# A change to a kernel

A Trainium2 kernel in raw Bass. Each change is traced through the code before it is run; then its result is given, and at the end why.

## The inputs

From the reference program:

~~~python
D_MODEL = 1024
BATCH = 1
SEQ = 512
DEPTH = 2
DEC_BATCH = 8
DEC_SEQ = 8
PAST_LEN = 256
PAGE_SIZE = 128
POOL_WIDTH = D_MODEL // 4
POOL_WINDOWS = (2, 4, 8, 16)
POOL_GROUP_W = POOL_WIDTH // len(POOL_WINDOWS)
POOL_KEEP = max(POOL_WINDOWS) - 1
GMLP_WIDTH = D_MODEL // 4
GMLP_GROUPS = 4
GMLP_GROUP_W = GMLP_WIDTH // GMLP_GROUPS
CHUNK = 128
N_HEADS = 8
HEAD_DIM = 64
N_KV_HEADS = 2
GQA = N_HEADS // N_KV_HEADS
NSA_WIDTH = N_HEADS * HEAD_DIM
ROT_DIM = HEAD_DIM // 4
ROPE_THETA = 500000.0
CMP_LEN = 32
CMP_STRIDE = 16
CMP_HIDDEN = 2 * HEAD_DIM
SEL_LEN = 64
SEL_TOPN = 16
WINDOW = 512
Q_BLOCK = 128
N_EXPERTS = 16
N_EXPERT_GROUPS = 4
EXPERTS_PER_GROUP = N_EXPERTS // N_EXPERT_GROUPS
TOP_K = 2
D_EXPERT = D_MODEL // 4
DN_ALPHA = (2 * DEPTH) ** 0.25
DN_BETA = (8 * DEPTH) ** -0.25
LN_EPS = 1e-5
NEG_INF = -1e30
FORCE = 1e9
IN_SPLITS = (POOL_WIDTH, GMLP_WIDTH, GMLP_WIDTH, NSA_WIDTH, 6 * N_KV_HEADS * HEAD_DIM, 3 * N_HEADS, 3 * D_MODEL)
~~~

## The kernel

This version passes the check below. Parts that the changes do not touch are left out, as marked.

~~~python
from contextlib import ExitStack
import numpy as np
import concourse.bass as bass
from concourse import mybir
F32 = mybir.dt.float32
F32R = mybir.dt.float32r
I32 = mybir.dt.int32
BF16 = mybir.dt.bfloat16
ALU = mybir.AluOpType
ACT = mybir.ActivationFunctionType
AX = mybir.AxisListType
D, SEQ, L = 1024, 512, 2
B, TS, PAST, PAGE = 8, 8, 256, 128
NS = B * TS
TOK = SEQ + NS
KT_D = D // 128
NT = SEQ // 128
TILES = [128] * NT + [NS]
NTT = len(TILES)
WIN = (2, 4, 8, 16)
KEEP = 15
HD, NH, NKV, GQA = 64, 8, 2, 4
CL, CS = 32, 16
HID = 128
E, EG, FE = 16, 4, 256
N_POOL = B * (PAST // PAGE) * 5 // 4
ALPHA = (2 * L) ** 0.25
EPS = 1e-5
NEG = -1e30
Q0, KV0, A0, V0, G0, TM = 0, 512, 1280, 1536, 1792, 1816
NCH = 4
CW = TM // NCH
# ... lines 33 to 38 left out
MAXCH = 24
SLOTS = MAXCH * 128
# ... lines 41 to 45 left out
               ("chunk", 32), ("gm", 128), ("gms", 64), ("blk", 4), ("rowhead", 4), ("mhalf", NTT), ("gsel", 256), ("lane", 128), ("row1", 1), ("tile128", 2 * NTT),
# ... lines 47 to 57 left out
def constants():
# ... lines 59 to 87 left out
    for w in WIN:
# ... lines 89 to 92 left out
        sb, sr = np.arange(B * KEEP) // KEEP, np.arange(B * KEEP) % KEEP - KEEP
# ... lines 94 to 107 left out
    put("chunk", np.tile(np.arange(32), (128, 1)))
# ... lines 109 to 111 left out
    put("rowhead", (r % 32 // 8)[:, None] == np.arange(4)[None])
    put("mhalf", np.full((128, NTT), -0.5))
    put("lane", np.tile(r, (128, 1)))
# ... lines 115 to 121 stand in the diff
    gs = np.zeros((64, 2, 128))
    for g in range(2):
        for p in range(128):
# ... lines 125 to 130 stand in the diff
    def after(self, ins):
# ... lines 132 to 154 stand in the diff
        k.x = sb("x", [128, NTT, D])
        k.xT, k.xT_low = two_types(nc, ctx, "xT", [128, KT_D, TOK])
        k.oT, k.oT_low = two_types(nc, ctx, "oT", [128, KT_D, TOK])
        k.pt = sb("page_ids", [1, B * PAST // PAGE], I32)
        k.mk = sb("mask16", [128, 6 * 128], BF16)
        k.rk = sb("count16", [128, 2, 128], BF16)
        k.wr = sb("w_router", [128, KT_D, E])
# ... lines 162 to 180 stand in the diff
                k.KT = sp("KT", [128, 2, SEQ])
                k.KTs = sp("KT_sample", [128, 2, NS])
# ... lines 183 to 189 left out
                k.s = {n: k.small[:, lo:hi] for n, (lo, hi) in _S.items()}
# ... lines 191 to 197 stand in the diff
            k.w_hi, k.w_lo = sem("gate_up_high"), sem("gate_up_low")
            merge(k)
            experts(k)
            nums = [s.num for s in k.sems]
# ... lines 202 to 223 stand in the diff
    pages_in, const_in, pages_sorted = sem("cmp_pages_in"), sem("constants_in"), sem("cmp_pages_sorted")
    pe_in = sem("cmp_pe_in")
    unit_done, z_done, z_out = sem("z_unit_done"), sem("z_done"), sem("z_out")
    z_cleared, x_restored = sem("z_cleared"), sem("xT_restored")
    roped, t_done, t_out = sem("roped"), sem("t_done"), sem("t_out")
# ... lines 229 to 233 left out
    d_done, d_out, mix_done, mix_out, y_done, y_out = (sem("pool_d_done"), sem("pool_d_out"), sem("mix_done"),
# ... lines 235 to 242 left out
                                           sem("cmp_prob_ready"))
# ... lines 244 to 263 stand in the diff
            spool = se("pool_state", [128, 256])
            pe_rows = se("pe_rows", [128, 2, CL // 2])
            pages = [k.qT[:, :, :].rearrange("p i s -> p (i s)").rearrange("p (h v t) -> p h v t", h=NKV, v=2),
# ... lines 267 to 274 stand in the diff
            u1 = se("u1", [128, 4, UW])
        dT = k.oT[:, 0:2, :]
        spare = k.oT[:, 4:8, :].rearrange("p a t -> p (a t)")
        bx, bt, hid = (spare[:, n * 4 * NB:(n + 1) * 4 * NB].rearrange("p (n m) -> p n m", n=4) for n in range(3))
# ... lines 279 to 285 stand in the diff
            cp = sl("cmp_probs", [128, NT, NH, 32])
# ... lines 287 to 289 left out
        block = ctx.enter_context(nc.Block())
# ... lines 291 to 295 left out
        TH = TOK // 2
# ... lines 297 to 316 left out
        def columns(n):
            kind, t, i, br = units[n]
# ... lines 319 to 327 left out
        @block.sync
        def _(sp):
            for u in range(NU):
# ... lines 331 to 345 stand in the diff
            sp.dma_start(io["o_pool_s"][l, :, 0:KEEP - TS, :], io["state_pool"][l, :, TS:KEEP, :]).then_inc(k.stored, 16)
            sp.wait_ge(roped, 2)
            for n, (op, os) in enumerate([("o_cmp_p", "o_cmp_s"), ("o_sel_p", "o_sel_s"), ("o_win_p", None)]):
                cols = slice(KV0 + 256 * n, KV0 + 256 * (n + 1))
                sp.dma_start(io[op][l].rearrange("(i p) c -> p i c", p=128), k.z[:, 0:NT, cols]).then_inc(k.stored, 16)
                if os:
                    sp.dma_start(io[os][l], k.z[0:NS, NT, cols]).then_inc(k.stored, 16)
                else:
                    for b in range(B):
                        sp.dma_start(io["o_win_s"][l, b, PAST - TS:PAST, :],
                                       k.z[b * TS:(b + 1) * TS, NT, cols]).then_inc(k.stored, 16)
            sp.wait_ge(z_out, NRES)
            sp.dma_start(io["o_pool_p"][l], k.z[128 - KEEP:128, NT - 1, A0:A0 + 256]).then_inc(k.stored, 16)
            for b in range(B):
                sp.dma_start(io["o_pool_s"][l, b, KEEP - TS:KEEP, :],
                               k.z[b * TS:(b + 1) * TS, NT, A0:A0 + 256]).then_inc(k.stored, 16)
            sp.wait_ge(vn_ready, 1)
            sp.dma_start(io["o_gmlp_s"][l], vn[0:NS, NT, :]).then_inc(vn_stored, 16)
# ... lines 364 to 373 stand in the diff
            pool.memset(k.z[64:128, NT, :], 0.0).then_inc(z_cleared, 1)
            pool.wait_ge(z_cleared, 1)
# ... lines 376 to 381 stand in the diff
                pool.dma_start(pages[j // 8][:, :, :, at:at + PAGE // 2], io["cmp_pages"][l, page]).then_inc(pages_in, 16)
            pool.wait_ge(const_in, 16)
            for q in range(4):
                unit_ended(pool, NU - 4 + q)
                ks = slice(2 * q, 2 * q + 2)
                pool.tensor_tensor(k.xT[:, ks, :], k.xT_low[:, ks, :].bitcast(F32),
                                   xh[:, ks, :].bitcast(F32), ALU.add).then_inc(x_restored, 1)
            pool.wait_ge(stat_ready, 1)
            k.pool.after(pool.tensor_scalar(rs[:, :], mv[:, :, 1], EPS, None, ALU.add))
            pool.tensor_tensor(rs[:, :], rs[:, :], c["mhalf"], ALU.pow).then_inc(rstd_ready, 1)
        def project_tensor(pe):
# ... lines 393 to 396 left out
            for u in range(NU):
                chunk, q = u // 4, u % 4
# ... lines 399 to 657 left out
        @block.tensor
        def _(pe):
            project_tensor(pe)
# ... lines 661 to 675 stand in the diff
                    if n == "u":
                        dst, rows, cols = uT[:, r // 2, r % 2 * TH:(r % 2 + 1) * TH], 128, TH
                    else:
                        dst, rows, cols = k.z[0:TILES[r], r, n * CW:(n + 1) * CW], TILES[r], CW
                    act.copy(dst, ps[0:rows, res % 8, 0:cols]).then_inc(z_out, 1)
            def sort_pages(part):
                if part == 0:
                    act.wait_ge(pages_in, 16 * NPAGES)
                if part < 4:
# ... lines 685 to 687 left out
                    act.copy(dst, src).then_inc(pages_sorted, 1)
# ... lines 689 to 752 left out
            def copies(n):
                kind, t, i, br = units[n]
                if kind == "cs":
                    return
                for h in range(NKV):
                    act.wait_ge(pt_done, 2 * nth_t[n] + h + 1)
                    if kind == "cmp":
                        act.copy(PTc[:, h, :], ps[:, 4 + h, :]).then_inc(pt_out, 1)
                        continue
                    v = nth_value[n]
                    if v >= 2:
                        act.wait_ge(av_done, v - 1)
                    w = {"kv": (t + 1) * 128, "scmp": 128, "skv": 256}[kind]
                    last = act.copy(PT[:, v % 2, h, 0:w], ps[:, 4 + h, 0:w])
                    if kind == "skv":
                        last = act.copy(PT[0:NS, v % 2, h, 256:384], ps[0:NS, 4 + h, 256:384])
                    last.then_inc(pt_out, 1)
# ... lines 770 to 789 left out
        def _(act):
            project_scalar(act)
            mix_scalar(act)
            attend_scalar(act)
        def project_vector(dve):
            def rope(base, n, step):
# ... lines 796 to 804 left out
                dve.tensor_tensor(half(0), t[0], t[1], ALU.subtract)
                return dve.tensor_tensor(half(8), t[2], t[3], ALU.add)
            def rest(low, src, high):
# ... lines 808 to 814 stand in the diff
                rest(wl[:, u % RING, 0:width[u]], w32[:, u % RING, 0:width[u]],
                     wh[:, u % HRING, 0:width[u]]).then_inc(w_lo, 1)
# ... lines 817 to 1000 left out
        def _(dve):
            project_vector(dve)
            mix_vector(dve)
            attend_vector(dve)
STATIC = 14
RING_E = 3
PIECES = 4
PW = 4096 // PIECES
EARLY = 3
class Norm:
    def __init__(self, k, name, row, eps, ctx):
        self.k, self.eps = k, eps
        sem = k.sem
        self.summed, self.rstd_ready = sem(name + "_stats"), sem(name + "_rstd")
# ... lines 1015 to 1024 stand in the diff
        eng.dma_start(self.vec[:, :, :], src).then_inc(self.vec_in, 16)
    def half_stats(self, dve, i, h):
        k, rows = self.k, TILES[i]
        return dve.bn_stats(self.st[0:rows, i, h, :], k.x[0:rows, i, h * 512:(h + 1) * 512])
    def spread(self, dve, i):
        k, rows = self.k, TILES[i]
# ... lines 1031 to 1034 left out
        rows = TILES[i]
# ... lines 1036 to 1039 left out
        k, rows = self.k, TILES[i]
# ... lines 1041 to 1043 left out
        for cols in halves:
# ... lines 1045 to 1048 left out
        for h, cols in enumerate(halves):
# ... lines 1050 to 1053 left out
    def transposes(self, pe, i):
        k, rows = self.k, TILES[i]
        if i:
            pe.wait_ge(self.t_out, i)
        for kk in range(KT_D):
            if kk % 4 == 0:
                pe.wait_ge(self.ready, 2 * i + kk // 4 + 1)
            last = pe.transpose(k.ps[:, 6 + kk // 4, kk % 4 * 128:kk % 4 * 128 + rows],
                                k.x[0:rows, i, kk * 128:(kk + 1) * 128], k.ident[0:rows, 0:rows])
        last.then_inc(self.t_done, 1)
    def copies(self, act, i):
        k, rows = self.k, TILES[i]
        act.wait_ge(self.t_done, i + 1)
        for h in range(2):
            last = act.copy(k.xT[:, 4 * h:4 * h + 4, i * 128:i * 128 + rows],
                            k.ps[:, 6 + h, :].rearrange("p (a t) -> p a t", a=4)[:, :, 0:rows])
        last.then_inc(self.t_out, 1)
def merge(k):
    nc, io, l, ps = k.nc, k.io, k.layer, k.ps
    sem = k.sem
    RING, HRING = 4, 3
    HALF = D // 2
    w_in, wo_in = [sem(f"w_in{n}") for n in range(RING)], [sem(f"wo_in{n}") for n in range(4)]
    x_hi, x_lo, w_hi, w_lo = sem("x_high_ready"), sem("x_low_ready"), sem("w_high_ready"), sem("w_low_ready")
    m_hi, m_lo, wo_hi, wo_lo = sem("merged_high"), sem("merged_low"), sem("wo_high"), sem("wo_low")
# ... lines 1079 to 1087 stand in the diff
        tg = sb("tanh_gate", [128, 2, TOK])
        part = sb("branch_part", [128, TOK])
# ... lines 1090 to 1096 left out
        norm = Norm(k, "ln1", 0, 4 * EPS, ctx)
        block = ctx.enter_context(nc.Block())
        TILE_OF = ((0, 1), (2, 3), (4, 5, 6, 7))
        TH = TOK // 2
# ... lines 1101 to 1107 left out
        def _(sp):
            for u in range(NU):
                if u >= RING:
                    sp.wait_ge(unit_done, u - RING + 1)
                dst = w32[:, u % RING, 0:width[u]]
                if u < NG_:
                    sp.dma_start(dst, io["wm"][l, u // 3, :, UNIT_AT[u % 3]:UNIT_AT[u % 3 + 1]]).then_inc(w_in[u % RING], 16)
                else:
                    kk = 2 * (u - NG_)
                    sp.dma_start(dst.rearrange("p (k n) -> p k n", k=2), io["wo"][l, :, kk:kk + 2, 0:HALF]
                                 ).then_inc(w_in[u % RING], 16)
            sp.wait_ge(unit_done, NG_)
            for q in range(4):
                sp.dma_start(wo32[:, 2 * q:2 * q + 2, :], io["wo"][l, :, 2 * q:2 * q + 2, HALF:D]).then_inc(wo_in[q], 16)
            norm.load(sp)
            sp.wait_ge(unit_done, NU)
            for n in range(RING_E):
                sp.dma_start(k.gu[:, n, :], io["we"][l, n, :, 0:4096]).then_inc(k.gu_in[n], 16)
                if n < 2:
                    sp.dma_start(k.dw[:, n, :], io["we"][l, n, :, 4096:6144]).then_inc(k.dw_in[n], 16)
# ... lines 1128 to 1133 stand in the diff
                pe.matmul(out, w[0], x[0], start=first, stop=False)
                pe.matmul(out, w[0], x[1], start=False, stop=False)
# ... lines 1136 to 1138 left out
            for u in range(NG_):
# ... lines 1140 to 1150 left out
                ks = TILE_OF[b]
# ... lines 1152 to 1309 left out
        def _(pool):
            for i in range(NTT):
                norm.rstd(pool, i)
class Chunk:
    def __init__(self, n, slot, side, half, nth):
        self.n, self.slot, self.side, self.half, self.nth = n, slot, side, half, nth
def fixed_chunk(c):
    return Chunk(c, c % RING_E, c % 2, c // 2, c // RING_E + 1)
# ... lines 1318 to 1320 left out
def experts(k):
    nc, io, l, ps, c = k.nc, k.io, k.layer, k.ps, k.c
    sem = k.sem
    ex_ready, sel_ready, rank_done = sem("exp_ready"), sem("choice_ready"), sem("rank_done")
    plan_ready, ex_clear = sem("plan_ready"), sem("exp_cleared")
    lanes_ready, table_done, table_ready = sem("lanes_ready"), sem("slot_table_done"), sem("slot_table_ready")
    gu_in, dw_in, w_hi, w_lo = k.gu_in, k.dw_in, k.w_hi, k.w_lo
    gu, guL, guH, dw = k.gu, k.guL, k.guH, k.dw
    idx_ready, x_in = sem("idx_ready"), [sem("rows_in_a"), sem("rows_in_b")]
    xt_done, xt_hi, xt_lo = sem("rowsT_done"), sem("rowsT_high"), sem("rowsT_low")
    gu_done, tanh_ready, silu_ready, h_ready = sem("gate_up_done"), sem("gate_tanh_ready"), sem("silu_ready"), sem("hidden_ready")
    ht_done, ht_out, dn_done, y_out = sem("hiddenT_done"), sem("hiddenT_out"), sem("down_done"), sem("y_out")
# ... lines 1333 to 1349 stand in the diff
            idx = [sb("row_idx_a", [128, 1], I32), sb("row_idx_b", [128, 1], I32)]
            odx = [sb("out_idx_a", [128, 1], I32), sb("out_idx_b", [128, 1], I32)]
            xg = [sb("rows_a", [128, D]), sb("rows_b", [128, D])]
            xTH, xTL = sb("rowsT_high", [128, KT_D, 128], F32R), sb("rowsT_low", [128, KT_D, 128], F32R)
# ... lines 1354 to 1364 stand in the diff
                best2, sums = sr("pair_best", [128, NTT * EG, 2]), sr("pair_sums", [128, NTT * EG, 3])
                gs, gr = sr("group_score", [128, NTT, EG]), sr("group_rank", [128, NTT, EG])
# ... lines 1367 to 1369 left out
                nov, basev = sr("n_over", [128, E]), sr("base", [128, E])
                over4 = sr("over4", [128, E, 4])
# ... lines 1372 to 1377 stand in the diff
            block = ctx.enter_context(nc.Block())
            XB, GB, HB, YB = 0, 2, 4, 5
# ... lines 1380 to 1383 left out
            def _(sp):
                def load_gu(ch, e):
                    sp.dma_start(gu[:, ch.slot, :], io["we"][l, e, :, 0:4096]).then_inc(gu_in[ch.slot], 16)
                def load_dw(ch, e):
                    sp.dma_start(dw[:, ch.slot, :], io["we"][l, e, :, 4096:6144]).then_inc(dw_in[ch.slot], 16)
                load_dw(fixed_chunk(2), 2)
                norm.load(sp)
                for n in range(RING_E, STATIC + 1):
                    if n < STATIC:
                        sp.wait_ge(gu_done, n - RING_E + 1)
                        load_gu(fixed_chunk(n), n)
                    if n > RING_E:
                        sp.wait_ge(dn_done, n - RING_E)
                        load_dw(fixed_chunk(n - 1), n - 1)
                with sp.Fori(0, pairs(sp)) as p:
                    two = [looped_chunk(p, a) for a in range(2)]
                    e = [sp.value_load(plan[0:1, bass.ds(ch.n, 1)], min_val=0, max_val=E - 1) for ch in two]
                    for a in range(2):
                        sp.wait_ge(gu_done, two[a].n - 1)
                        load_gu(two[a], e[a])
                    for a in range(2):
                        sp.wait_ge(dn_done, two[a].n - 1)
                        load_dw(two[a], e[a])
            @block.tensor
            def _(pe):
# ... lines 1409 to 1416 left out
                for a in (1, 0):
# ... lines 1418 to 1429 stand in the diff
                                            xg[side][:, kk * 128:(kk + 1) * 128], k.ident)
                    last.then_inc(xt_done, 1)
                def next_rows_t(ch):
                    pe.wait_ge(x_in[1 - ch.side], (ch.half + ch.side + 1) * 16)
                    rows_t(1 - ch.side)
                def gate_up(ch):
                    out = ps[:, GB + ch.side, :]
                    for kk in range(KT_D):
# ... lines 1438 to 1441 left out
                        cols = slice(kk * 512, (kk + 1) * 512)
# ... lines 1443 to 1481 left out
            def _(act):
# ... lines 1483 to 1522 left out
                with act.Fori(0, pairs(act)) as p:
                    two = [looped_chunk(p, a) for a in range(2)]
# ... lines 1525 to 1533 left out
            def _(pool):
                for a in range(2):
                    pool.memset(xg[a][:, :], 0.0).then_inc(rows_cleared, 1)
                pool.wait_ge(k.x1_stored, 16 * NTT)
                pool.wait_ge(rows_cleared, 2)
                pool.wait_ge(table_ready, 1)
                def gather(side, at):
                    pool.indirect_dma_start(xg[side][:, :], None, io["x1"], bass.IndirectOffsetOnAxis(at, 0),
# ... lines 1542 to 1548 stand in the diff
                    pool.sem_clear(idx_ready)
# ... lines 1550 to 1571 stand in the diff
                step = k.dve.after
# ... lines 1573 to 1634 left out
                for a in (1, 0):
                    dve.tensor_tensor(R[:, a * NTT:(a + 1) * NTT, :],
                                      lane[:, a * NTT:(a + 1) * NTT].unsqueeze(2).broadcast_to([128, NTT, 128]),
                                      c["lane"].unsqueeze(1).broadcast_to([128, NTT, 128]), ALU.is_equal).then_inc(lanes_ready, 1)
# ... lines 1639 to 1643 left out
                dve.scalar_tensor_tensor(table[:, 0, :], t, -1.0, unused[:, 0, :], ALU.add, ALU.add).then_inc(table_ready, 1)
# ... lines 1645 to 1648 left out
                step(dve.reciprocal(v[:, 2, :], v[:, 2, :]))
# ... lines 1650 to 1658 stand in the diff
                    step(dve.tensor_tensor(big[0:1, :, :], cumx[0:1, 1:E + 1].unsqueeze(1).broadcast_to([1, 32, E]),
                                           pf[:, 0:32].unsqueeze(2).broadcast_to([1, 32, E]), ALU.is_le))
# ... lines 1661 to 1669 left out
                def rows_low(count):
                    for h in range(2):
# ... lines 1672 to 1689 stand in the diff
                    two = [looped_chunk(p, a) for a in range(2)]
                    gate_up_low(two[0])
# ... lines 1692 to 1701 stand in the diff
                for i in range(NTT):
                    norm.rstd(pool, i)
                n = pool.value_load(plan[0:1, 32:33], min_val=1, max_val=(MAXCH - STATIC) // 2)
                for a in range(2):
                    pool.wait_ge(x_in[a], n * 16 + 16 * (STATIC // 2 + 1))
# ... lines 1707 to 1744 stand in the diff
    c = np.ascontiguousarray
    out = {}
    xp, xs = a["x_prompt"].reshape(SEQ, D), a["x_sample"].reshape(NS, D)
# ... lines 1748 to 1763 left out
    for b, br in enumerate((a["w_branch_pool"].reshape(L, 2, 128, D), a["w_branch_gmlp"].reshape(L, 2, 128, D), heads)):
        br = br.reshape(L, -1, 128, KT_D, 128).transpose(0, 3, 2, 1, 4).reshape(L, KT_D, 128, -1)
# ... lines 1766 to 1808 left out
def kernel(**inputs):
# ... lines 1810 to 1813 left out
    io = {n: nc.dram_tensor("in_" + n, v.shape, mybir.dt.from_np(v.dtype), kind="ExternalInput").ap() for n, v in arrays.items()}
    for n, shape in _OUTS:
        io[n] = nc.dram_tensor("out_" + n, shape, F32, kind="ExternalOutput").ap()
    io["x1"] = nc.dram_tensor("x1_rows", (TOK, D), F32).ap()
    io["ys"] = nc.dram_tensor("expert_rows", (SLOTS, D), F32).ap()
# ... lines 1819 to 1827 left out
~~~

## The check

Each version is built for the chip and then run in the instruction-level simulator with its race detector on. The run must end, and the outputs must be finite and agree with the reference within bounds. A version can fail by a data race, a semaphore race, a deadlock, NaN or inf, wrong values, a read of memory that it has not written, or a refusal by the build. The simulator fills memory that was never written with NaN and refuses most reads of bytes that still belong to an earlier tile.

## Change 1, to the kernel above

~~~diff
--- before.py
+++ after.py
@@ -115,7 +115,7 @@
     put("row1", r + 1)
     put("tile128", np.tile(128 * (np.arange(2 * NTT) % NTT), (128, 1)))
     put("over", np.tile(128 * (15 - np.arange(16)), (128, 1)))
-    spare = np.concatenate([np.zeros(MAXCH + 2), 2 * TOK + np.arange(MAXCH + 2)])
+    spare = np.concatenate([np.zeros(MAXCH + 2), TOK + np.arange(MAXCH + 2)])
     put("pad", np.where(r[:, None] < 127, 8192, spare[None]) + 1)
     put("fix", np.tile(np.where(np.arange(32) < 16, np.arange(32), 0), (128, 1)))
     put("e128", np.tile(128 * np.arange(16), (128, 1)))
@@ -125,6 +125,7 @@
             gs[(4 * g + p // 32) * 8 + p % 8, g, p] = 1
     put("gsel", gs)
     return c
+RING_Z = 4
 class Steps:
     def __init__(self, eng, sem):
         self.eng, self.sem, self.n = eng, sem, 0
@@ -132,23 +133,29 @@
         self.n += 1
         ins.then_inc(self.sem, 1)
         self.eng.wait_ge(self.sem, self.n)
+LAYER_NAME = [""]
+def sbuf(nc, name, shape, dt):
+    return nc.sbuf_tensor(name + LAYER_NAME[0], shape, dt)
 def two_types(nc, ctx, name, shape):
-    with nc.sbuf_tensor(name + "_low", shape, F32R) as low:
+    with sbuf(nc, name + "_low", shape, F32R) as low:
         pass
-    return ctx.enter_context(nc.sbuf_tensor(name, shape, F32)), low
+    return ctx.enter_context(sbuf(nc, name, shape, F32)), low
 class Ctx:
     pass
 def build(nc, io):
     with ExitStack() as ctx:
         k = Ctx()
         k.nc, k.io = nc, io
+        LAYER_NAME[0] = ""
         def sb(name, shape, dt=F32):
-            return ctx.enter_context(nc.sbuf_tensor(name, shape, dt))
+            return ctx.enter_context(sbuf(nc, name, shape, dt))
         k.sems = []
+        k.by_name = {}
         def sem(name):
-            s = ctx.enter_context(nc.semaphore(name))
-            k.sems.append(s)
-            return s
+            if name not in k.by_name:
+                k.by_name[name] = ctx.enter_context(nc.semaphore(name))
+                k.sems.append(k.by_name[name])
+            return k.by_name[name]
         k.sem = sem
         k.const = sb("const", [128, NCONST])
         k.c = {n: k.const[:, lo:hi] for n, (lo, hi) in _C.items()}
@@ -162,19 +169,18 @@
         k.br = sb("b_router", [128, E])
         k.ps = ctx.enter_context(nc.psum_tensor("ps", [128, 8, 512], F32))
         k.ident = k.c["ident"]
-        first_in = sem("first_inputs_in")
-        k.x_in = sem("x_in")
+        k.pt_in, k.router_in, k.x_in = sem("page_ids_in"), sem("router_in"), sem("x_in")
+        k.x0_in = [sem(f"x0T_in{q}") for q in range(4)]
+        k.first_w = [sem(f"z_first_w_in{u}") for u in range(RING_Z)]
         k.sems.clear()
         dve_s, act_s, pool_s = sem("dve_step"), sem("act_step"), sem("pool_step")
-        k.dve, k.act, k.pool = Steps(nc.vector, dve_s), Steps(nc.scalar, act_s), Steps(nc.gpsimd, pool_s)
-        prologue(k, first_in)
-        nc.all_engine_barrier(sems_to_clear=range(pool_s.num, pool_s.num + 1))
-        k.pool.n = 0
-        with nc.Fori(0, L) as layer:
-            k.layer = layer
+        for l in range(L):
+            k.layer = l
+            LAYER_NAME[0] = f"_{l + 1}" if l else ""
+            k.dve, k.act, k.pool = Steps(nc.vector, dve_s), Steps(nc.scalar, act_s), Steps(nc.gpsimd, pool_s)
             with ExitStack() as phase:
                 def sp(name, shape, dt=F32):
-                    return phase.enter_context(nc.sbuf_tensor(name, shape, dt))
+                    return phase.enter_context(sbuf(nc, name, shape, dt))
                 k.z = sp("z", [128, NTT, TM])
                 k.qT = sp("qT", [128, GQA, SEQ])
                 k.qsT = sp("qsT", [128, B, GQA, TS])
@@ -191,7 +197,7 @@
                 front(k)
             with ExitStack() as weights:
                 k.gu, k.guL = two_types(nc, weights, "gate_up", [128, RING_E, 4096])
-                k.dw = weights.enter_context(nc.sbuf_tensor("down", [128, RING_E, 2048], F32))
+                k.dw = weights.enter_context(sbuf(nc, "down", [128, RING_E, 2048], F32))
             k.guH = [t[:, :, :].rearrange("p a t -> p (a t)")[:, 0:4096] for t in (k.oT_low, k.xT_low)]
             k.gu_in = [sem(f"gate_up_in{n}") for n in range(RING_E)]
             k.dw_in = [sem(f"down_in{n}") for n in range(RING_E)]
@@ -202,22 +208,13 @@
             assert sorted(nums) == list(range(min(nums), max(nums) + 1))
             nc.gpsimd.dma_reset(range(min(nums), max(nums) + 1))
             nc.all_engine_barrier(sems_to_clear=range(min(nums), max(nums) + 1))
-def prologue(k, first_in):
-    nc, io = k.nc, k.io
-    with nc.Block() as block:
-        @block.sync
-        def _(sp):
-            sp.dma_start(k.pt[:, :], io["page_table"]).then_inc(first_in, 16)
-            sp.dma_start(k.xT[:, :, :], io["x0T"]).then_inc(first_in, 16)
-            sp.dma_start(k.wr[:, :, :], io["w_router"].rearrange("(k p) e -> p k e", p=128)).then_inc(first_in, 16)
-            sp.dma_start(k.br[:, :], io["br"]).then_inc(first_in, 16)
-            sp.dma_start(k.x[:, 0:NT, :], io["xp"].rearrange("(i p) d -> p i d", p=128)).then_inc(k.x_in, 16)
-            sp.dma_start(k.x[0:NS, NT, :], io["xs"]).then_inc(k.x_in, 16)
-            sp.wait_ge(first_in, 16 * 4)
+def first_weights(k, sp, l, u):
+    sp.dma_start(k.z_ring[:, u, :].rearrange("p (k n) -> p k n", k=2), k.io["wtm"][l, 0, :, 2 * u:2 * u + 2, :]
+                 ).then_inc(k.first_w[u], 16)
 def front(k):
     nc, io, l, ps, c = k.nc, k.io, k.layer, k.ps, k.c
     sem = k.sem
-    RING, HRING = 4, 3
+    RING, HRING = RING_Z, 3
     NPAGES = B * PAST // PAGE
     w_in, small_in = [sem(f"z_w_in{n}") for n in range(RING)], sem("small_in")
     x_hi, x_lo, w_hi, w_lo = sem("z_x_high"), sem("z_x_low"), sem("z_w_high"), sem("z_w_low")
@@ -244,20 +241,20 @@
     pt_done, pt_out, av_done = sem("pt_done"), sem("pt_out"), sem("av_done")
     o_done, o_out = sem("o_done"), sem("o_out")
     with ExitStack() as ctx:
-        st = ctx.enter_context(nc.sbuf_tensor("v_stats", [128, NTT, 6], F32))
-        mv = ctx.enter_context(nc.sbuf_tensor("v_mv", [128, NTT, 2], F32))
-        rs = ctx.enter_context(nc.sbuf_tensor("v_rstd", [128, NTT], F32))
-        bias = ctx.enter_context(nc.sbuf_tensor("cmp_bias", [128, 4], F32))
-        gt = ctx.enter_context(nc.sbuf_tensor("gate_tmp", [128, 2, NKV, 3, 4], F32))
-        mx = ctx.enter_context(nc.sbuf_tensor("row_max", [128, 3, NKV], F32))
-        den = ctx.enter_context(nc.sbuf_tensor("den", [128, 3, NKV], F32))
-        rden = ctx.enter_context(nc.sbuf_tensor("den_inverse", [128, 3, NKV], F32))
-        mxc = ctx.enter_context(nc.sbuf_tensor("cmp_max", [128, NT, NH], F32))
-        wc = ctx.enter_context(nc.sbuf_tensor("cmp_weight", [128, NT, NH], F32))
+        st = ctx.enter_context(sbuf(nc, "v_stats", [128, NTT, 6], F32))
+        mv = ctx.enter_context(sbuf(nc, "v_mv", [128, NTT, 2], F32))
+        rs = ctx.enter_context(sbuf(nc, "v_rstd", [128, NTT], F32))
+        bias = ctx.enter_context(sbuf(nc, "cmp_bias", [128, 4], F32))
+        gt = ctx.enter_context(sbuf(nc, "gate_tmp", [128, 2, NKV, 3, 4], F32))
+        mx = ctx.enter_context(sbuf(nc, "row_max", [128, 3, NKV], F32))
+        den = ctx.enter_context(sbuf(nc, "den", [128, 3, NKV], F32))
+        rden = ctx.enter_context(sbuf(nc, "den_inverse", [128, 3, NKV], F32))
+        mxc = ctx.enter_context(sbuf(nc, "cmp_max", [128, NT, NH], F32))
+        wc = ctx.enter_context(sbuf(nc, "cmp_weight", [128, NT, NH], F32))
         xh = k.oT_low
         with ExitStack() as early:
             def se(name, shape, dt=F32):
-                return early.enter_context(nc.sbuf_tensor(name, shape, dt))
+                return early.enter_context(sbuf(nc, name, shape, dt))
             XT = se("XT", [128, 2, CS // 2, NKV, UW])
             uT = se("uT", [128, 2, TOK])
             vn = se("vn", [128, NTT, 256])
@@ -267,8 +264,10 @@
                      se("cmp_pages_b", [128, NKV, 2, 512])[:, :, :, :]]
             rt = vn[:, :, :].rearrange("p i c -> p (i c)").rearrange("p (a c) -> p a c", a=4)
             with ExitStack() as rings:
-                w32, wl = two_types(nc, rings, "z_w_ring", [128, RING, 2 * CW])
-                wh = rings.enter_context(nc.sbuf_tensor("z_w_high_part", [128, HRING, 2 * CW], F32R))
+                if l == 0:
+                    k.z_ring, k.z_ring_low = two_types(nc, rings, "z_w_ring", [128, RING, 2 * CW])
+                    k.z_ring_high = rings.enter_context(sbuf(nc, "z_w_high_part", [128, HRING, 2 * CW], F32R))
+            w32, wl, wh = k.z_ring, k.z_ring_low, k.z_ring_high
             w1 = se("w1", [128, 2, CS, HID])
             wmT = se("wmT", [128, 4, 128])
             wmsT = se("wmsT", [128, 4, NS])
@@ -279,7 +278,7 @@
         hrep = spare[:, 12 * NB:12 * NB + NKV * 4 * 32].rearrange("p (h i c) -> p h i c", h=NKV, i=4)
         with ExitStack() as late:
             def sl(name, shape, dt=F32):
-                return late.enter_context(nc.sbuf_tensor(name, shape, dt))
+                return late.enter_context(sbuf(nc, name, shape, dt))
             P = sl("probs", [128, 3, NKV, 512])
             PT = sl("probsT", [128, 2, NKV, 512])
             PTc = sl("cmp_probsT", [128, NKV, 512])
@@ -331,15 +330,29 @@
                 n, kk = CHUNKS[u // 4], 2 * (u % 4)
                 if u >= RING:
                     unit_ended(sp, u - RING)
+                if u < RING:
+                    if l == 0:
+                        ks = slice(2 * u, 2 * u + 2)
+                        sp.dma_start(k.xT[:, ks, :], io["x0T"][:, ks, :]).then_inc(k.x0_in[u], 16)
+                        first_weights(k, sp, 0, u)
+                    if l == 0 and u == RING - 1:
+                        sp.dma_start(k.pt[:, :], io["page_table"]).then_inc(k.pt_in, 16)
+                    continue
                 src = io["wu"][l, :, kk:kk + 2, :] if n == "u" else io["wtm"][l, n, :, kk:kk + 2, :]
                 sp.dma_start(w32[:, u % RING, 0:width[u]].rearrange("p (k n) -> p k n", k=2), src
                              ).then_inc(w_in[u % RING], 16)
                 if u == RING:
                     sp.dma_start(k.const[:, :], io["consts"]).then_inc(const_in, 16)
                 if u == RING + 2:
+                    if l == 0:
+                        sp.dma_start(k.wr[:, :, :], io["w_router"].rearrange("(k p) e -> p k e", p=128)).then_inc(k.router_in, 16)
+                        sp.dma_start(k.br[:, :], io["br"]).then_inc(k.router_in, 16)
                     sp.dma_start(pe_rows[:, :, :], io["peT"][l]).then_inc(pe_in, 16)
                     sp.dma_start(k.small[:, :], io["small"][l]).then_inc(small_in, 16)
                     sp.dma_start(spool[0:B * KEEP, :], io["state_pool2"][l]).then_inc(small_in, 16)
+            if l == 0:
+                sp.dma_start(k.x[:, 0:NT, :], io["xp"].rearrange("(i p) d -> p i d", p=128)).then_inc(k.x_in, 16)
+                sp.dma_start(k.x[0:NS, NT, :], io["xs"]).then_inc(k.x_in, 16)
             sp.wait_ge(z_done, NRES)
             sp.dma_start(w1[:, :, :, :], io["w1"][l]).then_inc(w1_in, 16)
             sp.dma_start(io["o_win_s"][l, :, 0:PAST - TS, :], io["state_win"][l, :, TS:PAST, :]).then_inc(k.stored, 16)
@@ -364,10 +377,12 @@
             sp.wait_ge(u_done, 2)
             sp.wait_ge(x_ready, 2)
             sp.wait_ge(vn_stored, 16)
+            sp.wait_ge(k.pt_in, 16)
             for j in range(NPAGES):
                 page = sp.value_load(k.pt[0:1, j:j + 1], min_val=0, max_val=N_POOL - 1)
                 sp.dma_start(sel[:, j // 2, j % 2, :], io["sel_pages"][l, page]).then_inc(sel_in, 16)
             sp.dma_start(win[:, :, :, :], io["win_rows"][l]).then_inc(win_in, 16)
+            sp.wait_ge(k.router_in, 32)
             sp.wait_ge(k.stored, 16 * k.n_stored)
         @block.gpsimd
         def _(pool):
@@ -376,6 +391,7 @@
             for h in range(NKV):
                 k.pool.after(pool.memset(k.kcT[(1 - h) * HD:(2 - h) * HD, h, :], 0.0))
             unit_ended(pool, 0)
+            pool.wait_ge(k.pt_in, 16)
             for j in range(NPAGES):
                 page = pool.value_load(k.pt[0:1, j:j + 1], min_val=0, max_val=N_POOL - 1)
                 at = j % 8 * PAGE // 2
@@ -661,15 +677,22 @@
             mix_tensor(pe)
             attend_tensor(pe)
         def project_scalar(act):
-            act.wait_ge(z_cleared, 1)
             def x_high(q):
+                if l > 0:
+                    return
+                act.wait_ge(k.x0_in[q], 16)
                 act.copy(xh[:, 2 * q:2 * q + 2, :], k.xT[:, 2 * q:2 * q + 2, :]).then_inc(x_hi, 1)
             def w_high(u):
-                act.wait_ge(w_in[u % RING], 16 * (u // RING + 1))
+                if u < RING:
+                    act.wait_ge(k.first_w[u], 16 * (l + 1))
+                else:
+                    act.wait_ge(w_in[u % RING], 16 * (u // RING))
                 if u >= HRING:
                     unit_ended(act, u - HRING)
                 act.copy(wh[:, u % HRING, 0:width[u]], w32[:, u % RING, 0:width[u]]).then_inc(w_hi, 1)
             def results(chunk):
+                if chunk == 0:
+                    act.wait_ge(z_cleared, 1)
                 for r in range(BANKS[chunk]):
                     res, n = FIRST[chunk] + r, CHUNKS[chunk]
                     act.wait_ge(z_done, res + 1)
@@ -808,7 +831,8 @@
                 return dve.tensor_tensor(low, src, high.bitcast(F32), ALU.subtract)
             def x_low(q):
                 ks = slice(2 * q, 2 * q + 2)
-                dve.wait_ge(x_hi, q + 1)
+                if l == 0:
+                    dve.wait_ge(x_hi, q + 1)
                 rest(k.xT_low[:, ks, :], k.xT[:, ks, :], xh[:, ks, :]).then_inc(x_lo, 1)
             def w_low(u):
                 dve.wait_ge(w_hi, u + 1)
@@ -1015,10 +1039,10 @@
         self.centred, self.ready = sem(name + "_centred"), sem(name + "_ready")
         self.t_done, self.t_out, self.vec_in = sem(name + "_t_done"), sem(name + "_t_out"), sem(name + "_vec_in")
         nc = k.nc
-        self.vec = ctx.enter_context(nc.sbuf_tensor(name + "_gb", [128, 2, D], F32))
-        self.st = ctx.enter_context(nc.sbuf_tensor(name + "_st", [128, NTT, 2, 6], F32))
-        self.mv = ctx.enter_context(nc.sbuf_tensor(name + "_mv", [128, NTT, 2], F32))
-        self.rs = ctx.enter_context(nc.sbuf_tensor(name + "_rs", [128, NTT], F32))
+        self.vec = ctx.enter_context(sbuf(nc, name + "_gb", [128, 2, D], F32))
+        self.st = ctx.enter_context(sbuf(nc, name + "_st", [128, NTT, 2, 6], F32))
+        self.mv = ctx.enter_context(sbuf(nc, name + "_mv", [128, NTT, 2], F32))
+        self.rs = ctx.enter_context(sbuf(nc, name + "_rs", [128, NTT], F32))
         self.row = row
     def load(self, eng):
         src = self.k.io["ln"][self.k.layer, self.row:self.row + 2, :].unsqueeze(0).broadcast_to([128, 2, D])
@@ -1079,9 +1103,10 @@
     unit_done, g_ready, b_out, merged = sem("unit_done"), sem("gate_ready"), sem("branch_out"), sem("merged")
     m_done, m_out, x1_stored = sem("mix_product_done"), sem("mix_product_out"), sem("x1_stored")
     k.x1_stored, k.lg_done = x1_stored, sem("logits_done")
+    k.sum_started = sem("sum_rows_started")
     with ExitStack() as ctx:
         def sb(name, shape, dt=F32):
-            return ctx.enter_context(nc.sbuf_tensor(name, shape, dt))
+            return ctx.enter_context(sbuf(nc, name, shape, dt))
         w32, wl = two_types(nc, ctx, "w_ring", [128, RING, 1536])
         wh = sb("w_high", [128, HRING, 1536], F32R)
         xh = sb("xT_high", [128, KT_D, TOK], F32R)
@@ -1128,6 +1153,7 @@
             for i, rows in enumerate(TILES):
                 sp.wait_ge(norm.ready, 2 * i + 2)
                 sp.dma_start(io["x1"][i * 128:i * 128 + rows, :], k.x[0:rows, i, :]).then_inc(x1_stored, 16)
+                sp.dma_start(io["ys"][i * 128:i * 128 + rows, :], k.x[0:rows, i, :]).then_inc(k.sum_started, 16)
         @block.tensor
         def _(pe):
             def product(out, w, x, first, last):
@@ -1333,17 +1359,17 @@
     y_stored = [sem("y_stored_a"), sem("y_stored_b")]
     rows_cleared = sem("rows_cleared")
     x_stored = sem("layer_output_stored")
-    yg_in, y_added = [sem(f"y_rows_in{i}") for i in range(NTT)], sem("y_rows_added")
+    xs_in = [sem(f"sum_rows_in{i}") for i in range(NTT)]
+    split_ready, wslot_done, wcol_ready = sem("weights_split"), sem("slot_weights_done"), sem("chunk_weight_ready")
     with ExitStack() as outer:
         def so(name, shape, dt=F32):
-            return outer.enter_context(nc.sbuf_tensor(name, shape, dt))
+            return outer.enter_context(sbuf(nc, name, shape, dt))
         so("expert_weights", [128, RING_E, 6144])
         norm = Norm(k, "ln2", 2, EPS / ALPHA ** 2, outer)
-        wt = so("pair_weight", [128, 2, NTT])
         plan = so("plan", [1, 34], I32)
         with ExitStack() as ctx:
             def sb(name, shape, dt=F32):
-                return ctx.enter_context(nc.sbuf_tensor(name, shape, dt))
+                return ctx.enter_context(sbuf(nc, name, shape, dt))
             S3 = [128, NTT, E]
             NTAB = MAXCH + 2
             table = sb("slot_table", [128, 2, NTAB], I32)
@@ -1354,11 +1380,12 @@
             tgt = [sb("gtanh_a", [128, FE]), sb("gtanh_b", [128, FE])]
             h1 = [sb("hid_a", [128, FE]), sb("hid_b", [128, FE])]
             hT = sb("hidT", [128, 2, 128])
+            wslot, wcol = sb("slot_weight", [128, NTAB]), sb("chunk_weight", [128, 2])
             cum, cumx = sb("cum", [1, 1]), sb("cum_before", [128, E + 1])
             big, pf = sb("cmpbuf", [1, 32, E]), sb("plan_f", [1, 34])
             with ExitStack() as routing:
                 def sr(name, shape, dt=F32):
-                    return routing.enter_context(nc.sbuf_tensor(name, shape, dt))
+                    return routing.enter_context(sbuf(nc, name, shape, dt))
                 ex, aff, score, t1, place = sr("ex", S3), sr("aff", S3), sr("score", S3), sr("rt1", S3), sr("place", S3)
                 oh, pick = sr("onehot", [128, 2, NTT, E]), sr("pick", [128, 2, NTT, E])
                 both = sr("both", S3, BF16)
@@ -1372,6 +1399,9 @@
                 slotf = sr("slot_f", [128, 2, NTT])
                 sloti, lane, chunkno = (sr(n, [128, 2 * NTT], I32) for n in ("slot_i", "slot_lane_i", "slot_chunk_i"))
                 C3 = sr("slot_rows", [128, 2 * NTT, 3, NTAB], BF16)
+                CW3 = sr("slot_weights", [128, 2 * NTT, 3, NTAB], BF16)
+                wt, rest = sr("pair_weight", [128, 2, NTT]), sr("weight_rest", [128, 2, NTT])
+                w16 = sr("weight16", [128, 3, 2, NTT], BF16)
                 R = sr("slot_lane", [128, 2 * NTT, 128], BF16)
                 unused = sr("slot_unused", [128, 2, NTAB])
             y = [sb("y_a", [128, D]), sb("y_b", [128, D])]
@@ -1418,12 +1448,18 @@
                     pe.wait_ge(lanes_ready, 2 - a)
                     for i, rows in enumerate(TILES):
                         n = a * NTT + i
-                        pe.matmul(ps[:, 6, 0:NTAB], R[0:rows, n, :], C3[0:rows, n, 0, :],
-                                  start=(a == 1 and i == 0), stop=False, skip_group_check=True)
-                        last = pe.matmul(ps[:, 6, 0:(1 + a) * NTAB], R[0:rows, n, :],
-                                         C3[0:rows, n, 1:2 + a, :].rearrange("p w c -> p (w c)"),
-                                         start=False, stop=(a == 0 and i == NTT - 1), skip_group_check=True)
+                        for w in range(2):
+                            last = pe.matmul(ps[:, 6, 0:NTAB], R[0:rows, n, :], C3[0:rows, n, w, :],
+                                             start=(a == 1 and i == 0 and w == 0), stop=(a == 0 and i == NTT - 1 and w == 1),
+                                             skip_group_check=True)
                 last.then_inc(table_done, 1)
+                pe.wait_ge(split_ready, 1)
+                for n in range(2 * NTT):
+                    rows = TILES[n % NTT]
+                    for w in range(3):
+                        last = pe.matmul(ps[:, 7, 0:NTAB], R[0:rows, n, :], CW3[0:rows, n, w, :], start=(n == 0 and w == 0),
+                                         stop=(n == 2 * NTT - 1 and w == 2), skip_group_check=True)
+                last.then_inc(wslot_done, 1)
                 def rows_t(side):
                     for kk in range(KT_D):
                         last = pe.transpose(ps[:, XB + kk // 4, kk % 4 * 128:(kk % 4 + 1) * 128],
@@ -1542,7 +1578,8 @@
                                             bounds_check=TOK - 1, oob_is_err=False).then_inc(x_in[side], 16)
                 def scatter(side, at):
                     pool.indirect_dma_start(io["ys"], bass.IndirectOffsetOnAxis(at, 0), y[side][:, :], None,
-                                            bounds_check=2 * TOK + NTAB, oob_is_err=False).then_inc(y_stored[side], 16)
+                                            bounds_check=TOK + NTAB, oob_is_err=False, compute_op=ALU.add
+                                            ).then_inc(y_stored[side], 16)
                 def looked_up(dst, which, at):
                     pool.tensor_copy(dst[:, :], table[:, which, bass.ds(at, 1)]).then_inc(idx_ready, 1)
                     pool.wait_ge(idx_ready, 1)
@@ -1550,22 +1587,26 @@
                     return dst[:, 0:1]
                 for n in range(2):
                     gather(n, table[:, 0, n:n + 1])
+                for n in range(2):
+                    pool.wait_ge(xt_done, n + 1)
+                    gather(n, table[:, 0, n + 2:n + 3])
+                pool.wait_ge(table_ready, 2)
+                pool.wait_ge(k.sum_started, 16 * NTT)
                 for n in range(STATIC):
-                    pool.wait_ge(xt_done, n + 1)
-                    gather(n % 2, table[:, 0, n + 2:n + 3])
-                    if n == 1:
-                        pool.wait_ge(table_ready, 2)
+                    if n + 4 < STATIC + 2:
+                        pool.wait_ge(xt_done, n + 3)
+                        gather(n % 2, table[:, 0, n + 4:n + 5])
+                    pool.wait_ge(y_out, n + 1)
                     if n:
-                        pool.wait_ge(y_out, n)
-                        scatter((n - 1) % 2, table[:, 1, n - 1:n])
-                pool.wait_ge(y_out, STATIC)
-                scatter((STATIC - 1) % 2, table[:, 1, STATIC - 1:STATIC])
+                        pool.wait_ge(y_stored[(n - 1) % 2], 16 * ((n + 1) // 2))
+                    scatter(n % 2, table[:, 1, n:n + 1])
                 with pool.Fori(0, pairs(pool)) as p:
                     for a in range(2):
                         ch = looped_chunk(p, a)
                         pool.wait_ge(xt_done, ch.n + 1)
                         gather(a, looked_up(idx[a], 0, p * 2 + (STATIC + a + 2)))
                         pool.wait_ge(y_out, ch.n + 1)
+                        pool.wait_ge(y_stored[1 - a], p * 16 + 16 * (STATIC // 2 + a))
                         scatter(a, looked_up(odx[a], 1, p * 2 + (STATIC + a)))
             @block.vector
             def _(dve):
@@ -1650,9 +1691,16 @@
                 step(dve.tensor_scalar(v[:, 2, :], v[:, 2, :], 0.5 / ALPHA, None, ALU.mult))
                 step(dve.tensor_tensor(wt[:, :, :], v[:, 0:2, :], v[:, 2, :].unsqueeze(1).broadcast_to([128, 2, NTT]), ALU.mult))
                 step(dve.scalar_tensor_tensor(unused[:, 1, :], t, 0.0, pads[:, 1, :], ALU.is_equal, ALU.mult))
-                step(dve.scalar_tensor_tensor(unused[:, 1, :], t, -1.0, unused[:, 1, :], ALU.add, ALU.add))
-                dve.scalar_tensor_tensor(table[:, 1, :], ps[:, 6, NTAB:2 * NTAB], float(TOK), unused[:, 1, :], ALU.mult, ALU.add
-                                         ).then_inc(table_ready, 1)
+                dve.scalar_tensor_tensor(table[:, 1, :], t, -1.0, unused[:, 1, :], ALU.add, ALU.add).then_inc(table_ready, 1)
+                for w in range(3):
+                    step(dve.tensor_copy(w16[:, w, :, :], (wt if w == 0 else rest)[:, :, :]))
+                    if w < 2:
+                        step(dve.tensor_tensor(rest[:, :, :], (wt if w == 0 else rest)[:, :, :], w16[:, w, :, :], ALU.subtract))
+                for w in range(3):
+                    last = dve.tensor_tensor(CW3[:, :, w, :], C3[:, :, 2, :],
+                                             w16[:, w, :, :].rearrange("p a i -> p (a i)").unsqueeze(2).broadcast_to([128, n2, NTAB]),
+                                             ALU.mult)
+                last.then_inc(split_ready, 1)
                 def plan_chunks():
                     chunk = c["chunk"][0:1, :]
                     step(dve.tensor_scalar(pf[:, 0:32], chunk, 16.0, None, ALU.subtract))
@@ -1672,18 +1720,21 @@
                         dve.wait_ge(xt_hi, count * 2 - 1 + h)
                         dve.tensor_tensor(xTL[:, 4 * h:4 * h + 4, :], ps[:, XB + h, :].rearrange("p (a t) -> p a t", a=4),
                                           xTH[:, 4 * h:4 * h + 4, :].bitcast(F32), ALU.subtract).then_inc(xt_lo, 1)
-                def hidden(ch):
+                def hidden(ch, weight):
                     tg = tgt[ch.side][:, :]
                     dve.wait_ge(tanh_ready, ch.n + 1)
                     dve.scalar_tensor_tensor(tg, tg, 1.0, ps[:, GB + ch.side, 0:FE], ALU.add, ALU.mult).then_inc(silu_ready, 1)
                     dve.wait_ge(silu_ready, ch.n + 1)
-                    dve.tensor_tensor(h1[ch.side][:, :], tg, ps[:, GB + ch.side, FE:2 * FE], ALU.mult).then_inc(h_ready, 1)
+                    dve.scalar_tensor_tensor(h1[ch.side][:, :], tg, weight, ps[:, GB + ch.side, FE:2 * FE], ALU.mult, ALU.mult
+                                             ).then_inc(h_ready, 1)
                 rows_low(1)
+                dve.wait_ge(wslot_done, 1)
+                step(dve.tensor_copy(wslot[:, :], ps[:, 7, 0:NTAB]))
                 for n in range(STATIC):
                     if n + 1 < STATIC:
                         gate_up_low(fixed_chunk(n + 1))
                     rows_low(n + 2)
-                    hidden(fixed_chunk(n))
+                    hidden(fixed_chunk(n), wslot[:, n:n + 1])
                     if n == 1:
                         plan_chunks()
                 with dve.Fori(0, pairs(dve)) as p:
@@ -1692,10 +1743,11 @@
                     for a in range(2):
                         if a == 0:
                             gate_up_low(two[1])
-                        hidden(two[a])
+                        dve.tensor_copy(wcol[:, a:a + 1], wslot[:, bass.ds(p * 2 + (STATIC + a), 1)]).then_inc(wcol_ready, 1)
+                        dve.wait_ge(wcol_ready, p * 2 + (a + 1))
+                        hidden(two[a], wcol[:, a:a + 1])
                         rows_low(two[a].n + 2)
         with ExitStack() as ctx:
-            yg = ctx.enter_context(nc.sbuf_tensor("y_rows", [128, NTT, 2, D], F32))
             block = ctx.enter_context(nc.Block())
             @block.gpsimd
             def _(pool):
@@ -1707,38 +1759,41 @@
                 pool.wait_ge(k.stored, 16 * k.n_stored)
             @block.vector
             def _(dve):
-                for i, rows in enumerate(TILES):
-                    x = k.x[0:rows, i, :]
-                    dve.wait_ge(yg_in[i], 16)
-                    for a in range(2):
-                        dve.scalar_tensor_tensor(x, yg[0:rows, i, a, :], wt[0:rows, a, i:i + 1], x,
-                                                 ALU.mult, ALU.add).then_inc(y_added, 1)
-                        dve.wait_ge(y_added, 2 * i + a + 1)
+                for i in range(NTT):
+                    dve.wait_ge(xs_in[i], 16)
                     norm.half_stats(dve, i, 0)
                     k.dve.after(norm.half_stats(dve, i, 1))
                     norm.spread(dve, i)
                     norm.normalise(dve, i)
             @block.tensor
             def _(pe):
-                for i in range(NTT):
-                    norm.transposes(pe, i)
+                if l < L - 1:
+                    for i in range(NTT):
+                        norm.transposes(pe, i)
             @block.scalar
             def _(act):
-                for i in range(NTT):
-                    norm.copies(act, i)
+                if l < L - 1:
+                    for i, rows in enumerate(TILES):
+                        norm.copies(act, i)
+                        act.wait_ge(norm.t_out, i + 1)
+                        cols = slice(i * 128, i * 128 + rows)
+                        act.copy(k.oT_low[:, :, cols], k.xT[:, :, cols])
             @block.sync
             def _(sp):
                 n = sp.value_load(plan[0:1, 32:33], min_val=1, max_val=(MAXCH - STATIC) // 2)
                 for a in range(2):
                     sp.wait_ge(y_stored[a], n * 16 + 16 * (STATIC // 2))
-                pairs_of = io["ys"][0:2 * TOK, :].rearrange("(a t) d -> t a d", a=2)
                 for i, rows in enumerate(TILES):
-                    sp.dma_start(yg[0:rows, i, :, :], pairs_of[i * 128:i * 128 + rows, :, :]).then_inc(yg_in[i], 16)
-                for i, rows in enumerate(TILES):
-                    sp.wait_ge(norm.ready, 2 * i + 2)
-                    out = io["y_p"][i * 128:(i + 1) * 128, :] if i < NT else io["y_s"]
-                    sp.dma_start(out, k.x[0:rows, i, :]).then_inc(x_stored, 16)
-                sp.wait_ge(x_stored, 16 * NTT)
+                    sp.dma_start(k.x[0:rows, i, :], io["ys"][i * 128:i * 128 + rows, :]).then_inc(xs_in[i], 16)
+                if l < L - 1:
+                    for u in range(RING_Z):
+                        first_weights(k, sp, l + 1, u)
+                else:
+                    for i, rows in enumerate(TILES):
+                        sp.wait_ge(norm.ready, 2 * i + 2)
+                        out = io["y_p"][i * 128:(i + 1) * 128, :] if i < NT else io["y_s"]
+                        sp.dma_start(out, k.x[0:rows, i, :]).then_inc(x_stored, 16)
+                    sp.wait_ge(x_stored, 16 * NTT)
                 sp.wait_ge(k.stored, 16 * k.n_stored)
 def layouts(inp):
     a = {n: np.asarray(v) for n, v in inp.items()}
~~~

### Trace

1. The diff, in order.
 - `spare`: the spare scatter rows move from 2*TOK+n to TOK+n.
 - `RING_Z`, `sbuf`, `LAYER_NAME`, `by_name`: names per layer; semaphores reused by name.
 - `build`: `Fori` over layers becomes a Python loop; the prologue and its barrier go; new `pt_in`, `router_in`, `x0_in[4]`, `first_w[4]`.
 - `front`: `z_ring` is allocated only for l == 0; x0T, page ids and router loads move into the sync stream; `z_cleared` wait moves.
 - `project_scalar`, `x_low`: layer 1 skips the high copy.
 - `merge`: x rows are also stored to `ys`, on `sum_started`.
 - `experts`: bf16 split of the weights, `CW3`, PSUM bank 7, `wslot`, `wcol`; gathers run further ahead; scatters accumulate into `ys`; the last block reads sums and preloads the next ring.

2. Semaphore reuse. `k.sems.clear()` follows `first_w`, `x0_in`, `pt_in`, `router_in` and `x_in`, so these keep their values over the layer-end clear. `first_w[u]` reaches 16, then 32, and the wait is `16 * (l + 1)`. `router_in` receives two DMAs, and both layers wait for 32. The others are cleared each layer and `Steps` is rebuilt with n = 0, which agrees. Two uses of one name inside a layer would now merge; the printed names are distinct, and some name lines are left out.

3. Ring counts. Do units 4 and up wait for the right load? Units 0 to 3 use `continue`, so the first `w_in[0]` DMA is u = 4; the wait is `16 * (4 // 4)` = 16. For u = 8 it is 32. The load of u = 4 waits `unit_ended(sp, 0)`. Each count closes. `first_weights` names `wtm[l, 0]`; whether `CHUNKS[0]` is 0 stands in a left-out line.

4. Start of layer 0. The sync engine loads `k.xT[:, ks]` with `x0_in[u]`; Scalar waits `x0_in[q]` 16 before `act.copy(xh...)`; Vector waits `x_hi`. `k.pt` is loaded at u = 3, and both the sync and Pool readers wait `pt_in` 16. `wr` and `br` are loaded at u = 6 and the sync stream waits 32 before its end. `k.x` keeps `x_in`, whose wait is left out and which the old prologue did not wait for either. `results(0)` waits `z_cleared` before its first write of `z`.

5. Layer 1 input. `x_high` returns at once, so `xh` = `oT_low` needs another writer. The last block runs `act.copy(k.oT_low[:, :, cols], k.xT[:, :, cols])` after waiting `norm.t_out` i + 1, for all five tiles, columns 0 to 576. Scalar's queue is strict FIFO in the Trainium skill's ScalarE/PSUM account, and the wait covers the increment of the last copy. `guH` used these bytes only in earlier blocks. Vector then skips the `x_hi` wait. Whether Tensor waits `x_hi` itself stands in lines 399 to 657; the printed waits do not.

6. Does the preload overwrite a live tensor? In the last block `expert_weights` takes 73,728 bytes from the phase base, then `norm` 8,192 + 240 + 40 + 20 and `plan` 136: 82,356. The ring starts after z 36,320, qT 8,192, qsT 1,024, KT 4,096, KTs 512, then XT, uT 4,608, vn 5,120, `spool` 1,024, `pe_rows` 128 and `cmp_pages_b` 8,192, which is 69,216 before XT. XT is 128*UW bytes; with the units of 512 prompt rows and 8*256 sample rows at stride 16 UW is about 160, or 20,480. That gives about 89,700, with further unseen tensors only adding. UW is not printed, so this rests on an estimate, but the preload appears clear of `plan` and `norm`. In layer 1 the ring is not reallocated, yet `w1` starts where it did in layer 0 and its load waits `z_done` NRES.

7. Slot table. Planes 0 and 1 of `C3` sum into columns 0 to 25 of bank 6; the first of 20 matmuls has start, the last stop. `table[:, 1]` is t - 1 plus the pad, so a filled slot gives the token, 0 to 575. A spare gives at most 576 + 25 = 601, under the bound 602.

8. Weights. `CW3` reads `C3[:, :, 2, :]` for all ten n, whereas the old matmul read plane 2 only for a = 1. Is it written for a = 0? Its writer is left out, so this stays open. `wt` is split in three bf16 terms, each step fenced by `step`. Bank 7 gets 30 matmuls, start on the first only. Vector waits `wslot_done` and copies before `hidden(0)`. Could a down product overwrite bank 6 before Vector has read the slot table? It needs `hT` from `h_ready`, which follows that copy. Closed. `y` overlays the routing buffers, and is first written after the same `h_ready`.

9. `hidden`: `weight` is an SBUF [128,1] fp32 pointer scalar; only `ps` comes from PSUM, so the one-PSUM-tensor rule holds. In the loop `wcol_ready` counts 2p+1 and 2p+2, matching the waits.

10. Gathers. Before the loop chunks 0 to 3 are issued; n = 0 waits `xt_done` 3 and gathers chunk 4 over chunk 2's rows; n = 11 waits 14 and gathers chunk 15; n = 12 and 13 gather none. Sixteen in all, as before. Can Pool block scatter n on `xt_done` n+3? That needs chunk n+2's transpose, whose gather went out at n-2; chunk n+1's `y` needs scatter n-1, already issued. No cycle is visible.

11. Accumulates. The Trainium skill says an accumulating DMA must wait for an earlier one on the same bytes. n = 1 waits `y_stored[0]` 16; n = 2 `y_stored[1]` 16; n = 13 `y_stored[0]` 112. In the loop a = 0 waits side 1 at 16(7+p), a = 1 waits side 0 at 16(8+p). Each equals the scatters issued there. A chunk belongs to one expert, so real tokens are unique. The initial values come from merge, and Pool waits `sum_started` 80.

12. Spare rows. An empty lane 127 accumulates into row TOK+n, and merge writes only rows 0 to 575. So that read-modify-write meets bytes no printed line has written. Its own addend is finite, since an empty lane 127 gathers row 0 of `x1` and the slot weight is 0. Nothing printed reads those rows back: the last block loads tiles up to row 575. A NaN there cannot reach an output; whether the simulator objects inside the DMA is not shown.

13. Last block. Sync waits all scatters on both sides, then loads `ys` into `k.x`; Vector waits `xs_in[i]`. The earlier reads of `k.x` by the stores ended through `x1_stored` and `sum_started`, both waited by Pool. Layer 0 skips the output stores, layer 1 the transposes, so producers and consumers agree.

14. The riskiest access is the accumulating scatter into `ys`; `pool.wait_ge(y_stored[(n - 1) % 2], 16 * ((n + 1) // 2))` with `sum_started` closes its races. The untouched spare rows are the main doubt, ahead of plane 2 and the unprinted Tensor waits. No certain failure follows, so the forecast is a pass with reservation.

Verdict before the run: it passes the check (chance of passing: 66 in 100).

### Result

The version passed the check. It also gave the right result on a Trainium2 chip.

## Why change 1 passed

A near version read memory that it had not written, or went out of bounds:

~~~text
RuntimeError: Attempt to read data for sbuf tensor z_w_ring_2 (id: 162) accessed memory that's potentially conflicting with
  - z_w_ring (line 142, 
~~~

From that version to this one:

~~~diff
--- before.py
+++ after.py
@@ -265,7 +265,8 @@
             rt = vn[:, :, :].rearrange("p i c -> p (i c)").rearrange("p (a c) -> p a c", a=4)
             with ExitStack() as rings:
-                w32, wl = two_types(nc, rings, "z_w_ring", [128, RING, 2 * CW])
-                k.z_ring = w32
-                wh = rings.enter_context(sbuf(nc, "z_w_high_part", [128, HRING, 2 * CW], F32R))
+                if l == 0:
+                    k.z_ring, k.z_ring_low = two_types(nc, rings, "z_w_ring", [128, RING, 2 * CW])
+                    k.z_ring_high = rings.enter_context(sbuf(nc, "z_w_high_part", [128, HRING, 2 * CW], F32R))
+            w32, wl, wh = k.z_ring, k.z_ring_low, k.z_ring_high
             w1 = se("w1", [128, 2, CS, HID])
             wmT = se("wmT", [128, 4, 128])
~~~

The easiest place to break was the weight ring that layer 1 inherits. In layer 0's last block, `first_weights(k, sp, l + 1, u)` loads layer 1's first four units through `k.z_ring`. Layer 1 then reads them as `w32`.

In the near version every layer called `two_types(nc, rings, "z_w_ring", ...)`. With `LAYER_NAME`, layer 1 got a new tensor, `z_w_ring_2`, while the DMA had written through the handle of `z_w_ring`. The message says that a read of `z_w_ring_2` met memory potentially conflicting with `z_w_ring`: the bytes still belonged to the earlier tensor. The reading instruction is not named; likely it is Scalar's `act.copy(wh[...], w32[...])` for one of the first units, after `first_w[u]`.

In this version `if l == 0:` makes the allocation once, and `w32, wl, wh = k.z_ring, k.z_ring_low, k.z_ring_high` gives writer and reader the same handle. The deciding rule comes from the check and the message: bytes are read under the tensor that wrote them.

The count agrees as well: `first_w[u]` is created before `k.sems.clear()`, so the layer-end clear leaves it alone, and it reaches 16 and then 32 against `16 * (l + 1)`. The accumulating scatters are kept apart by the `y_stored` waits and by `sum_started` at 80.

The trace in hindsight. Step 6 came nearest to deciding it: "In layer 1 the ring is not reallocated". It asked only whether the preload overwrites live bytes, and did not state that one handle must serve both writer and reader. Step 3 gives the counts and step 2 the 16-then-32 waits.

Step 6's 89,700 rests on a guessed UW. Steps 3, 5 and 8 leave `CHUNKS`, Tensor's `x_hi` waits and plane 2 of `C3` to left-out lines; the correct result settles these for this run. The pass also settles step 12 as far as the check goes: accumulating into unwritten rows past 575, if it occurred, raised no failure.

To carry over. When a buffer is filled in one layer for use in the next, check that the next layer reads it through the same tensor handle, since a new allocation at the same address is another tensor to the simulator; if the next layer waits on the fill's semaphore, check also that this semaphore escapes the layer-end clear.
